# A change to a kernel

A Trainium2 kernel in Tile. Each change is traced through the code before it is run; then its result is given, and at the end why.

## The inputs

From the reference program:

~~~python
D_MODEL = 1024
BATCH = 1
SEQ = 256
DEPTH = 1
MEM_LEN = 256
D_MIX = D_MODEL
SSD_DIM = D_MIX // 2
SSD_HEAD_DIM = 64
SSD_HEADS = SSD_DIM // SSD_HEAD_DIM
SSD_GROUPS = 2
SSD_STATE = 64
CONV_K = 4
CHUNK = 128
SB_DIM = D_MIX - SSD_DIM
SB_HEAD_DIM = 64
SB_HEADS = SB_DIM // SB_HEAD_DIM
Q_BLOCK = 128
XA_HEADS = 4
XA_HEAD_DIM = 128
XA_DIM = XA_HEADS * XA_HEAD_DIM
D_FF = 4 * D_MODEL
EPS = 1e-5
GN = SSD_GROUPS * SSD_STATE
CONV_DIM = SSD_DIM + 2 * GN
IN_DIM = SSD_DIM + CONV_DIM + SSD_HEADS + 3 * SB_DIM
DEPTH_2 = 2
N_MIXERS = 2
N_CONV_LAYERS = (DEPTH_2 + N_MIXERS - 1) // N_MIXERS
N_NSA_LAYERS = DEPTH_2 // N_MIXERS
CONV_WIDTH = 31
N_HEADS = 16
HEAD_DIM = 64
N_KV = 4
GROUP = N_HEADS // N_KV
ROT_DIM = HEAD_DIM // 4
ROPE_THETA = 500000.0
CMP_LEN = 32
CMP_STRIDE = 16
CMP_HIDDEN = 256
SEL_LEN = 64
SEL_TOPK = 16
WINDOW = 512
D_FF_2 = 2816
FFN_CONV_WIDTH = 3
EPS_2 = 1e-6
PROJ_SIZES = (N_HEADS * HEAD_DIM,) + (N_KV * HEAD_DIM,) * 6 + (3 * N_HEADS,)
def setup_inputs(seed=0):
    out = dict(first_inputs(seed))
    for name, value in second_inputs(seed + 1).items():
        if name != "x":
            out[name + "_2"] = value
    return out
def setup_inputs(seed=0):
    import zlib
    import numpy as np
    out = dict(_drawn_inputs(seed))
    spreads = {}
    factors = {'conv_b': 3.416,
     'ssd_norm_g': 4.237,
     'sb_norm_g': 4.076,
     'norm_xa_g': 8.0,
     'norm_mem_g': 8.0,
     'norm_ff_g': 3.09,
     'conv_b_pw1_2': 3.88,
     'conv_ln_b_2': 4.075,
     'nsa_q_norm_2': 8.0,
     'nsa_kc_norm_2': 8.0,
     'nsa_ks_norm_2': 8.0,
     'nsa_kw_norm_2': 8.0,
     'nsa_pe_k_2': 8.0,
     'ffn_b_dw_2': 4.377}
    for name, (base, spread) in spreads.items():
        noise = np.random.default_rng([zlib.crc32(name.encode()), seed]).standard_normal(out[name].shape)
        drawn = base * np.exp(spread * noise) if base else spread * noise
        out[name] = __import__('jax').numpy.asarray(drawn.astype(out[name].dtype))
    for name, factor in factors.items():
        out[name] = (out[name] * factor).astype(out[name].dtype)
    return out
~~~

## The kernel

This version passes the check below. Parts that the changes do not touch are left out, as marked.

~~~python
import math
from contextlib import ExitStack
import numpy as np
import concourse.bass as bass
import concourse.tile as tile
from concourse import mybir
from concourse._compat import with_exitstack
F32 = mybir.dt.float32
F32R = mybir.dt.float32r
BF = mybir.dt.bfloat16
AF = mybir.ActivationFunctionType
ALU = mybir.AluOpType
AX = mybir.AxisListType
P = 128
T = 256
D = 1024
ND = 8
# ... lines 18 to 22 left out
NC4 = 8
NT2 = 8
NT1 = 4
FRONT_ORDER = "D0 X2 Z0 Q0 S0 X0 W0 Z1 W1 b0 L0 u2 u4 X1 u1 Q1 u0 Q2 L1 T0 E0 B0 G0 T1 u3 Y0 W4 G1 Y1 y0 b4 W2 W5 Q3 b1 W3 b2 V0 W6 y1 n0 W7 b3 b6 V1 b5 O1 b7 O3 O0 O2 a0 s0 N0 q0 w0 q1 o0 w1 w2 o1 w3 o2 o3"
NSA_ORDER = "W1 K1 W0 R1 G0 K0 H0 g0 p0 h0 R0 H1 n0 r0 C0 p1 n1 w0 h1 V0 w1 V1 c0 t0 r1 c1 p2 C1 u0 t1 n2 w2 r2 u1 c2 w3 o0 p3 t2 w4 o1 n3 u2 t3 r3 w5 o2 w6 o3 t4 c3 w7 t5 t6 o4 o5 u3 t7 o6 o7"
# ... lines 28 to 183 left out
def _offsets(items):
    o, out = 0, {}
    for name, n, *_ in items:
# ... lines 187 to 190 left out
_CONS = [("ident", P), ("ones", P), ("eps", 4), ("strict", P), ("tri", P), ("negtri", P), ("negone", P), ("blk", P), ("rot", P),
         ("cos", T), ("sin", T), ("cmpadd", 64), ("cmpmul", 64), ("pad", 2), ("sbmask", P), ("cmask", P)]
_COFF, _CN = _offsets(_CONS)
def _constants():
# ... lines 195 to 200 left out
    c["strict"] = i > j
    c["tri"] = i <= j
    c["negtri"] = -1.0 * (i >= j)
# ... lines 204 to 227 left out
    return np.concatenate([np.asarray(c[n], np.float32) for n, _ in _CONS], axis=1)
# ... lines 229 to 232 left out
def kernel_body(ctx: ExitStack, tc: tile.TileContext, x: bass.AP, mem: bass.AP, stream: bass.AP,
                           vecs: bass.AP, cons: bass.AP, out: bass.AP):
    nc = tc.nc
    cpool = ctx.enter_context(tc.tile_pool(name="cpool", bufs=1))
    wpool = ctx.enter_context(tc.tile_pool(name="wpool", bufs=1))
    apool = ctx.enter_context(tc.tile_pool(name="apool", bufs=1))
    spool = ctx.enter_context(tc.tile_pool(name="spool", bufs=2))
# ... lines 240 to 247 left out
    def mm(ps, l, r, start, stop, **kw):
        pe.matmul(ps, l, r, start=start, stop=stop, skip_group_check=True, **kw)
    masks = _COFF["sbmask"][0]
    ct = cpool.tile([P, masks], F32, name="ct")
    vt = cpool.tile([P, _VN], F32, name="vt")
    first = _COFF["strict"][0]
    idle = spool.tile([P, 2, T], BF, tag="t2", name="idle", bufs=NT2)
# ... lines 255 to 259 left out
    for key, width, _ in _PLAN:
# ... lines 261 to 265 left out
    def load_tokens(name, j):
        t = spool.tile([P, 2, T], F32, tag="t2", name="xin", bufs=NT2)
# ... lines 268 to 271 left out
    def con(name):
        o, n = _COFF[name]
        return ct[:, o:o + n]
# ... lines 275 to 277 left out
    ident, ones = con("ident"), con("ones")
    eps1, eps2, one, eps12 = (con("eps")[:, i:i + 1] for i in range(4))
# ... lines 280 to 284 left out
    def chunk(key, n):
# ... lines 286 to 288 left out
        act.activation(hi[:, :width], raw[:, :width], AF.Copy)
# ... lines 290 to 300 left out
    def up_pair(key, j, xs, mid=None):
        ps = up_bank([P, 2, T], "ps_" + key)
        if not any(x is xs for x in fed):
            fed.append(xs)
            ws = [chunk((key, 2 * j + i), P) for i in range(2)]
            for kt in range(0, ND, 2):
                for i in range(2):
                    for k in (kt, kt + 1):
                        mm_b(ps[:, i, :], ws[i], k, slice(None), xs, k, k == 0 and i == 0, k == ND - 1)
# ... lines 310 to 312 left out
        for i in range(2):
# ... lines 314 to 316 left out
            for kt in range(ND):
                mm_b(ps[:, i, :], w, kt, slice(None), xs, kt, kt == 0 and i == 0, kt == ND - 1)
        return ps
    def wide_pair(key, j, xs):
        ps = [bank([P, 2, T], "ps_" + key) for bank in (up_bank, ms_bank)]
# ... lines 322 to 338 left out
    def joined(dst, ps):
        act.activation(dst, ps[:, 1, :], AF.Copy)
# ... lines 341 to 356 left out
    class Acc:
# ... lines 358 to 360 left out
        def part(self, b, ws, xs, kx, last):
            for i in range(2):
                o = 2 * b + i
                for kt in range(2):
                    mm_b(self.b[b][:, i, :], ws[kt], 0, slice(P * o, P * o + P), xs, kx + kt,
# ... lines 366 to 375 left out
    def split(xs, sl, src):
        act.activation(xs.h[sl], src, AF.Copy)
        dve.tensor_sub(xs.l[sl], src, xs.h[sl].bitcast(F32))
    def pair_tile():
        t = apool.tile([P, ND, 2, T], F32R, tag="x", name="x", bufs=2)
# ... lines 381 to 383 left out
    def u_tile():
        t = apool.tile([P, 2, 2, T], F32R, tag="c4", name="us", bufs=NC4)
        return W(t[:, 0], t[:, 1])
    def rs_of(ss, n, eps, name, rows=P):
        r = spool.tile([P, T], F32, tag="rs", name=name, bufs=3)
# ... lines 389 to 391 left out
    def rt(r):
        return r.row() if isinstance(r, Norm) else r
    def rb(r, n=2):
        return rt(r)[:, None, :].to_broadcast([P, n, T])
    def square_sum(pairs, gain=None):
        sq = []
        for p, h2 in enumerate(pairs):
            sq.append(spool.tile([P, 2, T], F32, tag="t2", name="sq", bufs=NT2))
# ... lines 400 to 411 left out
    class Norm:
        def __init__(self, gain, eps, name="x", n=ND):
            self.xs = pair_tile()
            self.gain, self.eps, self.n, self.rs, self.pairs = gain, eps, n, None, []
        def feed(self, p, h2):
            for i in range(2):
                g = vec(self.gain, 2 * p + i)
                s = (slice(None), 2 * p + i)
                act.activation(self.xs.h[s], h2[:, i, :], AF.Copy, scale=g)
                dve.scalar_tensor_tensor(self.xs.l[s], h2[:, i, :], g, self.xs.h[s].bitcast(F32),
                                         op0=ALU.mult, op1=ALU.subtract)
            self.pairs.append(h2)
        def row(self):
            if self.rs is None:
# ... lines 426 to 428 left out
                self.rs = rs_of(ss, P * self.n, self.eps, "rs")
            return self.rs
    def tok_col(row):
        row = rt(row)
        ps = ms_bank([P, 2], "ps_col")
# ... lines 434 to 437 left out
        return c
    def v_cols(key, j, xs, col, v, ws=()):
        ps = up_bank([P, 2, 256], "ps_v")
        for hf in range(2):
            w = ws[hf] if hf < len(ws) else chunk((key, 2 * j + hf), 256)
            for t in range(2):
                for kt in range(4):
                    mm_a(ps[:, t, :], xs, 4 * hf + kt, slice(P * t, P * t + P), w, kt, slice(None),
                         hf == 0 and kt == 0 and t == 0, hf == 1 and kt == 3)
        if isinstance(col, Norm):
            col = tok_col(col)
        for t in range(2):
            act.activation(v[:, t, 256 * j:256 * j + 256], ps[:, t, :], AF.Copy, scale=col[:, t:t + 1])
        return col
    def new_h(name="hT"):
        return apool.tile([P, ND, T], F32, tag="hT", name=name)
    def dump(h):
        for t in range(2):
            for q in range(4):
                ps = ms_bank([P, 256], "ps_t")
                for i in range(2):
                    pe.transpose(ps[:, P * i:P * i + P], h[:, 2 * q + i, P * t:P * t + P], ident)
                ot = spool.tile([P, 256], F32, tag="t2", name="ot", bufs=NT2)
                act.activation(ot, ps, AF.Copy)
                nc.sync.dma_start(out[0, P * t:P * t + P, 256 * q:256 * q + 256], ot)
    mn = Norm("g_mem", eps1)
    wxv = [chunk(("xv", 0), 256)]
    nc.scalar.dma_start(ct[:, :first], cons[:, :first])
    mem_in += [load_tokens("memT", j) for j in range(1, 4)]
    wxv.append(chunk(("xv", 1), 256))
    for j in range(4):
        mn.feed(j, mem_in[j])
    ms_ = mn.xs
    kv = apool.tile([P, 2, 4, T], F32, tag="b8", name="kv")
    kxT = kv[:, 0]
    vx = kv[:, 1].rearrange("p (a b) t -> p a (b t)", a=2)
    col = v_cols("xv", 0, ms_, mn, vx, wxv)
    v_cols("xv", 1, ms_, col, vx)
    hT = new_h()
    for j in range(4):
        load(hT[:, 2 * j:2 * j + 2, :].rearrange("p a t -> p (a t)"), ("xT", j))
    nm = Norm("g_mix", eps1)
    for j in range(4):
        nm.feed(j, hT[:, 2 * j:2 * j + 2, :])
    xs, rs = nm.xs, nm
    for j in range(2):
        ps = up_pair("xk", j, ms_)
        dve.tensor_mul(kxT[:, 2 * j:2 * j + 2, :], ps, rb(mn))
        if j == 0:
            nc.sync.dma_start(vt[:, 16:], vecs[:, 16:])
        else:
            nc.sync.dma_start(ct[:, first:], cons[:, first:masks])
            mt = spool.tile([P, 2, P], F32, tag="t1", name="mt", bufs=NT1)
            nc.sync.dma_start(mt, cons[:, masks:].rearrange("p (a b) -> p a b", a=2))
    identb = cpool.tile([P, P], BF, name="identb")
    dve.tensor_copy(identb, ident)
    sbm = cpool.tile([P, 3, P], BF, name="sbm")
    pool.memset(sbm, 0.0)
    dve.tensor_copy(sbm[:, 0, :], mt[:, 0, :])
    dve.tensor_copy(sbm[:, 2, :], mt[:, 0, :])
    cmb = cpool.tile([P, 2, P], BF, name="cmb")
    dve.tensor_copy(cmb, mt[:, 1:2, :].to_broadcast([P, 2, P]))
    def squares_four(y):
        sq = [spool.tile([P, 2, T], F32, tag="t2", name="sq", bufs=NT2) for _ in range(2)]
        for p in range(2):
            act.activation(sq[p], y[:, 2 * p:2 * p + 2, :], AF.Square)
        return folded(*sq)
    def norm_four(y, sq, gain, eps, dst, k0):
        ss = ms_bank([P, T], "ss4")
        mm(ss, ones, sq, True, True)
        r = rs_of(ss, 512, eps, "rs4")
        for i in range(4):
            dve.scalar_tensor_tensor(y[:, i, :], y[:, i, :], vec(gain, i), r, op0=ALU.mult, op1=ALU.mult)
            split(dst, (slice(None), k0 + i), y[:, i, :])
    def four(name):
        return apool.tile([P, 4, T], F32, tag="c4", name=name, bufs=NC4)
    xc4 = four("xc4")
    xbc = spool.tile([P, 2, T], F32, tag="bcm", name="xbc", bufs=1)
    xc = [xc4[:, i, :] for i in range(4)] + [xbc[:, i, :] for i in range(2)]
    dt = spool.tile([P, 2, 8], F32, tag="dt", name="dt", bufs=1)
# ... lines 518 to 525 stand in the diff
        xp = spool.tile([P, 2, T + 3], F32, tag="xpad", name="xpad", bufs=2)
        pool.memset(xp[:, :, 0:3], 0.0)
        dve.tensor_mul(xp[:, :, 3:], ps, rb(rs))
        for i in range(2):
            f = 2 * j + i
            act.activation(xc[f], xp[:, i, 3:], AF.Identity, scale=vec("conv_w", 4 * f + 3), bias=vec("conv_b", f))
            for k in range(3):
                dve.scalar_tensor_tensor(xc[f], xp[:, i, k:k + T], vec("conv_w", 4 * f + k), xc[f],
                                         op0=ALU.mult, op1=ALU.add)
    def dt_raw(_):
        wdt = chunk(("dt", 0), 8)
        pdt = ms_bank([8, T], "pdt")
        for kt in range(ND):
            mm_b(pdt, wdt, kt, slice(0, 8), xs, kt, kt == 0, kt == ND - 1)
        st["dtr"] = dtr = spool.tile([8, T], F32, tag="t1", name="dtr", bufs=NT1)
        dve.tensor_mul(dtr, pdt, rt(rs)[0:8])
        dve.tensor_scalar(dtr, dtr, vec("dt_b")[0:8], None, op0=ALU.add)
    def dt_steps(_):
        pdt2 = ms_bank([P, 2, 8], "pdt2")
        for t in range(2):
            pe.transpose(pdt2[:, t, :], st["dtr"][:, P * t:P * t + P], ident[0:8, 0:8])
        act.activation(dta, pdt2, AF.Abs)
        fn(dta, dta, AF.Exp, scale=-1.0)
        fn(dta, dta, AF.Ln, bias=one)
# ... lines 550 to 555 stand in the diff
        ps = up_pair("z", j, xs)
        dve.tensor_mul(st["zs"][:, 2 * j:2 * j + 2, :], ps, rb(rs))
    def silu(i):
        c2 = xbc if i == 2 else xc4[:, 2 * i:2 * i + 2, :] if i < 2 else st["zs"][:, 2 * i - 6:2 * i - 4, :]
        fn(c2, c2, AF.Silu)
    def xdt_of(c):
        if "xdt" not in st:
            st["xdt"] = apool.tile([P, 2, 8, 64], F32, tag="c4", name="xdt", bufs=NC4)
        ps = acc_bank([P, 8, 64], "xt")
        for f in range(4):
# ... lines 566 to 577 stand in the diff
        pe.transpose(pb, xc[4][:, 0:P], ident)
        bm = spool.tile([P, P], F32, tag="t1", name="bm", bufs=NT1)
        act.activation(bm, pb, AF.Copy)
        xds = spool.tile([P, 8, 64], F32, tag="t2", name="xds", bufs=NT2)
        dve.tensor_mul(xds, st["xdt"][:, 0], st["dec", 0][:, :, P - 1:P].to_broadcast([P, 8, 64]))
# ... lines 583 to 590 stand in the diff
            dve.tensor_copy(ab_[:, :, g, :], dta[:, 1, 4 * g:4 * g + 4, None].to_broadcast([P, 4, 64]))
        pe_ = acc_bank([P, 4, P], "eac")
        for j in range(4):
            mm(pe_[:, j, :], ab_[:, j].rearrange("p a b -> p (a b)"), con("tri"), j == 0, True)
        st["cme"] = cme = spool.tile([P, 4, P], F32, tag="t2", name="cme", bufs=NT2)
        fn(cme, pe_, AF.Exp)
        dve.tensor_mul(cme, cme, xc[5][:, None, P:T].to_broadcast([P, 4, P]))
    def grams(c):
        cb = spool.tile([P, 2, P], F32, tag="t1", name="cb", bufs=NT1)
        d = st["dec", c]
        for g in range(2):
            r = slice(64 * g, 64 * g + 64)
            pc = ms_bank([P, P], "pc")
            mm(pc, xc[4][r, P * c:P * c + P], xc[5][r, P * c:P * c + P], True, True)
            dve.tensor_mul(cb[:, g, :], pc, con("tri"))
        for g in range(2):
            dve.tensor_mul(d[:, 4 * g:4 * g + 4, :], d[:, 4 * g:4 * g + 4, :], cb[:, g:g + 1, :].to_broadcast([P, 4, P]))
    def scan(c):
        if not c:
            st["py"] = [acc_bank([P, 2, T], "py%d" % i) for i in range(2)]
        for hd in range(8):
            f, u = divmod(hd, 2)
            g = hd // 4
# ... lines 614 to 621 stand in the diff
        dve.tensor_mul(xc4[:, 2 * p:2 * p + 2, :], xc4[:, 2 * p:2 * p + 2, :], st["zs"][:, 2 * p:2 * p + 2, :])
        if p:
            st["sq"] = squares_four(xc4)
    def ssd_norm(_):
        norm_four(xc4, st["sq"], "g_ssd", eps1, ya, 0)
    def residual(acc, h, nm=None, bias=None):
        hn = h
        for p in range(4):
            s = slice(2 * p, 2 * p + 2)
            if bias is None:
                dve.tensor_add(hn[:, s, :], acc.b[p], h[:, s, :])
            else:
                for i in range(2):
                    dve.scalar_tensor_tensor(hn[:, 2 * p + i, :], acc.b[p][:, i, :], vec(bias, 2 * p + i),
                                             h[:, 2 * p + i, :], op0=ALU.add, op1=ALU.add)
            if nm is not None:
                nm.feed(p, hn[:, s, :])
        return hn
    def sb_value(j):
        if "v" not in st:
# ... lines 642 to 659 stand in the diff
        fn(ab, ab, AF.Exp, scale=-1.0)
        fn(ab, ab, AF.Ln, bias=one)
        sp = spool.tile([P, 3, P], F32, tag="sb_p", name="sb_p")
        dve.scalar_tensor_tensor(sp, ps, 0.0, ab, op0=ALU.max, op1=ALU.add)
        parts = W(*[spool.tile([P, 3, P], F32R, tag="t2", name="sb_" + p, bufs=NT2) for p in "hl"])
        split(parts, slice(None), sp)
        st["zt", hd] = ps, sp, parts
    def sb_breaks(hd):
        ps, sp, parts = st["zt", hd]
        mm(ps, negtri, parts.h, False, False)
        mm(ps, negtri, parts.l, False, False)
        mm(ps[:, 1, :], con("negone"), sp[:, 2, :], False, True)
        st["w", hd] = w = spool.tile([P, 3, P], F32, tag="t2", name="sb_w", bufs=NT2)
        fn(w, ps, AF.Exp)
    def sb_out(i):
        po = ms_bank([P, T], "po")
        for u in range(2):
            r = slice(64 * u, 64 * u + 64)
            c = slice(128 * i + 64 * u, 128 * i + 64 * u + 64)
            w = st["w", 2 * i + u]
            mm(po[r, :], st["v"][:, 0, c], w[:, 0:2, :], True, False)
            mm(po[r, P:T], st["v"][:, 1, c], w[:, 2, :], False, True)
        act.activation(st["oT"][:, i, :], po, AF.Copy)
    def wo_first(_):
        st["acc"] = Acc("wo")
        st["acc"].add(("wo", 0), ya, 0)
    def sb_squares(_):
        st["sq"] = squares_four(st["oT"])
    def mixed(_):
        norm_four(st["oT"], st["sq"], "g_sb", eps1, ya, 4)
        st["acc"].add(("wo", 2), ya, 2)
        st["acc"].last(("wo", 4), ya, 4, ya, 6)
        st["nm"] = Norm("g_xa", eps1)
        residual(st["acc"], hT, st["nm"])
    sc = 1.0 / math.sqrt(128.0)
    def xa_query(j):
        if not j:
            st["qx"], st["ox"] = four("qx"), pair_tile()
        ps = up_pair("xq", j, st["nm"].xs)
        dve.tensor_mul(st["qx"][:, 2 * j:2 * j + 2, :], ps, rb(st["nm"]))
    def xa_weights(hd):
        ps = acc_bank([P, 2, T], "xl")
        for t in range(2):
            mm(ps[:, t, :], st["qx"][:, hd, P * t:P * t + P], kxT[:, hd, :], t == 0, True)
        nmx = spool.tile([P, 2], F32, tag="nmx", name="nmx")
        dve.tensor_reduce(nmx, ps, axis=AX.X, op=ALU.max)
        dve.tensor_scalar(nmx, nmx, -sc, None, op0=ALU.mult)
        e = spool.tile([P, 2, T], F32, tag="t2", name="xe", bufs=NT2)
        sm = spool.tile([P, 2], F32, tag="xsm", name="xsm")
        for t in range(2):
            fn(e[:, t, :], ps[:, t, :], AF.Exp, bias=nmx[:, t:t + 1], scale=sc, accum_out=sm[:, t:t + 1])
        dve.reciprocal(sm, sm)
        for t in range(2):
            dve.tensor_scalar(e[:, t, :], e[:, t, :], sm[:, t:t + 1], None, op0=ALU.mult)
        st["e", hd] = e
    def xa_out(hd):
        e, ox = st["e", hd], st["ox"]
        pt = up_bank([P, 2, T], "xpt")
        for m in range(2):
            for t in range(2):
                pe.transpose(pt[:, m, P * t:P * t + P], e[:, t, P * m:P * m + P], ident)
        et = spool.tile([P, 2, T], F32, tag="t2", name="xet", bufs=NT2)
        act.activation(et, pt, AF.Copy)
        po = ms_bank([P, T], "xpo")
        for m in range(2):
            mm(po, vx[:, m, P * hd:P * hd + P], et[:, m, :], m == 0, m == 1)
        s = (slice(None), hd)
        act.activation(ox.h[s], po, AF.Copy)
        dve.tensor_sub(ox.l[s], po, ox.h[s].bitcast(F32))
    steps = {"X": xbc_pair, "D": dt_raw, "S": dt_steps, "Z": gate, "u": silu, "T": xdt_of, "L": decay, "B": state,
             "E": reads, "G": grams, "Y": scan, "y": gated, "n": ssd_norm, "V": sb_value, "Q": sb_query,
             "W": sb_weights, "b": sb_breaks, "O": sb_out, "s": sb_squares, "a": wo_first, "N": mixed,
             "q": xa_query, "w": xa_weights, "o": xa_out}
    for step in FRONT_ORDER.split():
        steps[step[0]](int(step[1]))
    ox = st["ox"]
    acc = Acc("xo")
    acc.last(("xo", 0), ox, 0, ox, 2)
    nm = Norm("g_ff", eps1)
    hT = residual(acc, hT, nm)
    xs, rs = nm.xs, nm
    acc = Acc("ff2")
    pend = None
    for j in range(NF1 // 2 + 1):
        if j < NF1 // 2:
            ps = wide_pair("ff1", j, xs)
            rt(rs)
            r = spool.tile([P, 2, T], F32, tag="t2", name="fr", bufs=NT2)
            for i in range(2):
                joined(r[:, i, :], ps[i])
            dve.scalar_tensor_tensor(r, r, 0.0, rb(rs), op0=ALU.max, op1=ALU.mult)
            u = spool.tile([P, 2, T], F32, tag="t2", name="fu", bufs=NT2)
            act.activation(u, r, AF.Square)
            us = u_tile()
            split(us, slice(None), u)
# ... lines 755 to 759 left out
    gg = cpool.tile([P, 8], F32, name="gg")
    ones_e = spool.tile([P, P], F32, tag="t1", name="ones_e", bufs=NT1)
    dve.tensor_scalar(ones_e, ones, EPS2, None, op0=ALU.mult)
    dve.tensor_mul(gg, vec("g_fin", 0, 8), vec("g_m0", 0, 8))
    class Norm2(Norm):
        def __init__(self):
            self.xs, self.rs, self.pairs = pair_tile(), None, []
        def feed(self, p, h2):
            for i in range(2):
                f = 2 * p + i
                act.activation(self.xs.h[:, f, :], h2[:, i, :], AF.Copy, scale=gg[:, f:f + 1])
                dve.scalar_tensor_tensor(self.xs.l[:, f, :], h2[:, i, :], gg[:, f:f + 1], self.xs.h[:, f, :].bitcast(F32),
                                         op0=ALU.mult, op1=ALU.subtract)
            self.pairs.append(h2)
        def row(self):
            if self.rs is None:
# ... lines 776 to 780 left out
                self.rs = rs_of(ssb, D, eps12, "rsb")
                self.ra = rs_of(ssa, D, eps1, "ra1")
            return self.rs
        def h(self):
            for f in range(ND):
                dve.scalar_tensor_tensor(hT[:, f, :], hT[:, f, :], vec("g_fin", f), self.ra, op0=ALU.mult, op1=ALU.mult)
    nm2 = nm = Norm2()
    hT = residual(acc, hT, nm)
    xs, rs = nm.xs, nm
    cv = {}
    def dft_load():
        raw, _ = raw_chunk(("dft", 0))
# ... lines 793 to 797 left out
        act.activation(hi[:, :512], raw[:, :512], AF.Copy)
# ... lines 799 to 801 left out
        cv["g"] = spool.tile([P, 2, P], F32, tag="rs", name="ginv", bufs=3)
        act.activation(cv["g"], raw[:, 512:768].rearrange("p (m n) -> p m n", m=2), AF.Copy)
        cv["v"] = apool.tile([P, 2, D], F32, tag="b8", name="spec")
        cv["raw"], cv["taps"] = raw, taps
    def tap_spectra(m, b):
        s = slice(512 * b, 512 * b + 512)
        ps = up_bank([P, 512], "ps_sp")
        mm(ps, cv["raw"][0:32, 768 + P * m:768 + P * m + P], cv["taps"][0:32, s], True, True)
        act.activation(cv["v"][:, m, s], ps, AF.Copy)
    def project(key):
        kind, b = key
        cv[key] = ps = [acc_bank([P, 512], "ps_pw%d" % t) for t in range(2)]
        cv["b", key] = bb = spool.tile([P, 512], F32, tag="bb", name="bb", bufs=2)
        off = offs["b_pw1", 0][0] + 512 * b + D * (kind == "g")
        row = stream[off:off + 512]
        nc.sync.dma_start(bb, bass.AP(row.tensor, row.offset, [[0, P], [1, 512]]))
        for k in range(4):
# ... lines 819 to 821 left out
            for t in range(2):
                for kt in range(2):
                    mm_a(ps[t], xs, 2 * k + kt, slice(P * t, P * t + P), w, kt, slice(None),
# ... lines 825 to 829 left out
    def biased(key, t):
        y = spool.tile([P, 512], F32, tag="t2", name="pw", bufs=NT2)
        dve.scalar_tensor_tensor(y, cv[key][t], cv["col"][:, t:t + 1], cv["b", key], op0=ALU.mult, op1=ALU.add)
# ... lines 833 to 837 left out
    def glu(b):
        if not b:
            ut = apool.tile([P, 2, 2, D], F32R, tag="x", name="ut", bufs=2)
            cv["u"] = W(ut[:, 0], ut[:, 1])
        for t in range(2):
            y = biased(("a", b), t)
            dve.tensor_mul(y, y, cv["s", b][t])
            split(cv["u"], (slice(None), t, slice(512 * b, 512 * b + 512)), y)
    def forward(b, t, banks):
        s = slice(512 * b, 512 * b + 512)
        u = cv["u"]
        for m in range(2):
# ... lines 850 to 855 left out
            q = apool.tile([P, 512], F32, tag="c4", name="sq", bufs=NC4)
            dve.scalar_tensor_tensor(q, ps, con("pad")[:, m:m + 1], cv["v"][:, m, s], op0=ALU.add, op1=ALU.mult)
# ... lines 858 to 863 left out
            cv["st", t] = spool.tile([P, 2, 6], F32, tag="bst", name="bst")
        dve.bn_stats(cv["st", t][:, b, :], ps)
    def normed(t):
# ... lines 867 to 871 left out
        dve.scalar_tensor_tensor(r[:, 1:2], mv[:, 0:1], -1.0, r[:, 0:1], op0=ALU.mult, op1=ALU.mult)
        for b in range(2):
            y = spool.tile([P, 512], F32, tag="t2", name="yn", bufs=NT2)
            if b == 1 - t:
                dve.tensor_scalar(y, cv["y", b, t], mv[:, 0:1], r[:, 0:1], op0=ALU.subtract, op1=ALU.mult)
# ... lines 877 to 885 left out
    def activated(p):
        y = spool.tile([P, 2, T], F32, tag="t2", name="ya", bufs=NT2)
        for i in range(2):
            f = 2 * p + i
            fn(y[:, i, :], cv["t", p][:, i, :], AF.Silu, scale=vec("ln_g", f), bias=vec("ln_b", f))
            split(ys, (slice(None), f), y[:, i, :])
# ... lines 892 to 925 left out
    xs, rs = nm.xs, nm
    def ffn_up(lay, j, xs, rs, us):
        wd, bd = "w_dw%d" % lay, "b_dw%d" % lay
        ps = wide_pair("up%d" % lay, j, xs)
        a = spool.tile([P, 2 + T], F32, tag="t1", name="fa", bufs=NT1)
        pool.memset(a[:, 0:2], 0.0)
        joined(a[:, 2:], ps[0])
        dve.tensor_mul(a[:, 2:], a[:, 2:], rt(rs))
        vv = spool.tile([P, T], F32, tag="t1", name="fv", bufs=NT1)
        joined(vv, ps[1])
        dve.tensor_mul(vv, vv, rt(rs))
        c = spool.tile([P, T], F32, tag="t1", name="fc", bufs=NT1)
        act.activation(c, a[:, 2:], AF.Identity, scale=vec(wd, 3 * j + 2), bias=vec(bd, j))
        for k in range(2):
            dve.scalar_tensor_tensor(c, a[:, k:k + T], vec(wd, 3 * j + k), c, op0=ALU.mult, op1=ALU.add)
        fn(c, c, AF.Silu)
        dve.tensor_mul(c, c, vv)
        split(us, (slice(None), j % 2), c)
    def conv_ffn(lay, xs, rs, add, last):
        n, u = NF2 // 2, {}
        for j in range(n + 1):
            if j < n:
                u[j] = u_tile()
                for i in range(2):
                    ffn_up(lay, 2 * j + i, xs, rs, u[j])
# ... lines 951 to 955 left out
    conv_ffn(0, xs, rs, lambda j, u: acc.add(("dn0", 2 * j), u, 0),
# ... lines 957 to 959 left out
    xs, rs = nm.xs, nm
    kh = apool.tile([P, 4, 2, T], F32R, tag="b8", name="kh")
    kl = [apool.tile([P, 2, 2, T], F32R, tag="c4", name="kl%d" % u, bufs=NC4) for u in range(2)]
    halves = (slice(0, 64), slice(64, 128))
    for u in range(2):
        pool.memset(kl[u][halves[1 - u]].bitcast(F32), 0.0)
    def head_norm(src, gain, y, n=2 * T):
        sq = spool.tile([P, 2, T], F32, tag="t2", name="hsq", bufs=NT2).rearrange("p a t -> p (a t)")[:, :n]
        act.activation(sq, src, AF.Square)
        ps = ms_bank([P, 2 * T], "hms")[:, :n]
        mm(ps, con("blk"), sq, True, True)
        fn(sq, ps, AF.Ln, bias=eps2)
        fn(sq, sq, AF.Exp, scale=-0.5)
        dve.scalar_tensor_tensor(y, src, vec(gain) if isinstance(gain, str) else gain, sq, op0=ALU.mult, op1=ALU.mult)
        return y
    def rope(y):
        pr = ms_bank([P, 2, T], "rot")
        mm(pr, con("rot"), y, True, True)
        t1 = spool.tile([P, 2, T], F32, tag="t2", name="rt", bufs=NT2)
        dve.tensor_mul(t1, pr, rb(con("sin")))
        t2 = spool.tile([P, 2, T], F32, tag="t2", name="rt2", bufs=NT2)
        dve.tensor_mul(t2, y, rb(con("cos")))
        dve.tensor_add(t1, t1, t2)
        return t1
    def windows(key, pen):
        ps = up_pair(key, 0, xs)
        kc = spool.tile([P, 2, T], F32, tag="t2", name="kc", bufs=NT2)
        dve.tensor_mul(kc, ps, rb(rs))
        x2 = apool.tile([P, 4, T], F32, tag="c4", name="x2", bufs=NC4)
        pool.dma_start(x2[0:64, 1:4:2, :], kc[64:128])
        pool.dma_start(x2[64:128, 0:3:2, 0:T - 1], kc[0:64, :, 1:])
        act.activation(x2[0:64, 0:3:2, :], kc[0:64], AF.Copy)
        act.activation(x2[64:128, 1:4:2, 0:T - 1], kc[64:128, :, 1:], AF.Copy)
        zf = apool.tile([P, 16, 4, 15], F32, tag="c4", name="zf", bufs=NC4)
        xw = x2.rearrange("p g (n m w) -> p m g n w", m=8, w=2)[..., 0]
        for half in range(2):
            dve.tensor_add(zf[:, 8 * half:8 * half + 8], xw[:, :, :, half:half + 15],
                           vec(pen, 8 * half, 8)[:, :, None, None].to_broadcast([P, 8, 4, 15]))
        return zf.rearrange("p m g n -> p m (g n)")
    def hidden(wk, z):
        ps = acc_bank([P, 256], "pz")
# ... lines 1001 to 1005 left out
    def gated(ps):
        hs, hc = [spool.tile([60, 256], F32, tag="t1", name="hc", bufs=NT1) for _ in range(2)]
        act.activation(hs, ps[64:124], AF.Copy)
# ... lines 1009 to 1019 left out
    vn = apool.tile([P, 2, 2, T], F32, tag="c4", name="vn", bufs=NC4)
    def keys(a):
        kk, gain = (("nks", "g_ks"), ("nkw", "g_kw"))[a]
        ps = up_pair(kk, 0, xs)
        kr = spool.tile([P, 2, T], F32, tag="t2", name="kr", bufs=NT2)
        dve.tensor_mul(kr, ps, rb(rs))
# ... lines 1026 to 1028 left out
    def values(a):
        v_cols(("nvs", "nvw")[a], 0, xs, rs, vn[:, a])
    def key_parts(a):
        k = rope(st["y", a])
        for u, r in enumerate(halves):
            act.activation(kh[r, u:4:2, a, :], k[r], AF.Copy)
# ... lines 1035 to 1045 left out
    def n_gates():
        wg = chunk(("ng", 0), 48)
        pg = ms_bank([48, T], "pg")
        for kt in range(ND):
            mm_b(pg, wg, kt, slice(0, 48), xs, kt, kt == 0, kt == ND - 1)
        gt = spool.tile([48, T], F32, tag="t1", name="gt", bufs=NT1)
        dve.tensor_mul(gt, pg, rt(rs)[0:48])
# ... lines 1053 to 1063 left out
    dve.tensor_scalar(gq, vec("g_q"), -0.125, None, op0=ALU.mult)
    cadd = con("cmpadd").rearrange("p (t n) -> p t n", t=2)
    cmul = con("cmpmul").rearrange("p (t n) -> p t n", t=2)
    qn8 = {}
    qq = {}
    def n_project(j):
        ps = up_pair("nq", j, xs)
        qn8[j] = spool.tile([P, 2, T], F32, tag="t2", name="qraw", bufs=NT2)
        dve.tensor_mul(qn8[j], ps, rb(rs))
# ... lines 1073 to 1075 left out
    def n_rope(j):
        qq[j] = apool.tile([P, 2, 2, T], F32R, tag="c4", name="qq", bufs=NC4)
        q = rope(qn8[j])
        for u, r in enumerate(halves):
            act.activation(qq[j][r, :, u, :], q[r], AF.Copy)
# ... lines 1081 to 1084 left out
    def n_weights(i):
        gp, qp, gsel = i // 4, qq[i // 2][:, i % 2], g_of(i)
        es = []
        for t in range(2):
# ... lines 1089 to 1091 left out
            if t == 0:
                e = spool.tile([P, 2, 2, n], F32, tag="t2", name="ne0", bufs=NT2)
            else:
                e = apool.tile([P, 2, 2, n], F32, tag="c4", name="ne1", bufs=NC4)
# ... lines 1096 to 1111 left out
            for u in range(2):
                for a in range(2):
                    pool.tensor_scalar(e[:, u, a, :], e[:, u, a, :], sm2[:, u, a:a + 1], 0.0, op0=ALU.mult, op1=ALU.add)
            es.append(e)
        return es
    def n_cmp(j):
# ... lines 1118 to 1123 left out
        ec = spool.tile([P, 2, 4, 32], F32, tag="t1", name="ec", bufs=NT1)
        dve.tensor_sub(ec, cadd[:, :, None, :].to_broadcast([P, 2, 4, 32]), pc)
# ... lines 1126 to 1128 left out
        dve.tensor_sub(ecv, ecv, mx[:, :, None].to_broadcast([P, 8, 32]))
        fn(ec, ec, AF.Exp)
        dve.tensor_mul(ec, ec, cmul[:, :, None, :].to_broadcast([P, 2, 4, 32]))
# ... lines 1132 to 1138 left out
        dve.tensor_mul(ecv, ecv, sm[:, :, None].to_broadcast([P, 8, 32]))
        return ec
    def n_turn(es):
        pts = []
        for t in range(2):
            for kt in range(t + 1):
# ... lines 1145 to 1148 left out
                s = spool.tile([P, 4, P], F32, tag="t2", name="nps", bufs=NT2)
                act.activation(s, pt, AF.Copy)
                pts.append((t, kt, s))
        return pts
    def n_turn_cmp(ec):
# ... lines 1154 to 1156 left out
        ect = spool.tile([P, T], F32, tag="t1", name="ect", bufs=NT1)
        dve.tensor_copy(ect, pct)
        return ect
    def n_out(i, pts, ect):
# ... lines 1161 to 1169 left out
        sl = (slice(None), i)
        act.activation(ot.h[sl], po, AF.Copy)
        dve.tensor_sub(ot.l[sl], po, ot.h[sl].bitcast(F32))
    def cmp_keys(hk):
# ... lines 1174 to 1178 left out
        act.activation(kcr, pk, AF.Copy)
        y = head_norm(kcr, "g_kc", kcr, 60)
        for g in range(4):
            r = slice(64 * (g % 2), 64 * (g % 2) + 64)
# ... lines 1183 to 1195 left out
    st = {}
# ... lines 1197 to 1221 left out
    xs, rs = nm.xs, nm
    htok = apool.tile([P, 2, D], F32, tag="b8", name="htok")
    for t in range(2):
        for q in range(2):
# ... lines 1226 to 1228 left out
            act.activation(htok[:, t, 512 * q:512 * q + 512], ps.rearrange("p a b -> p (a b)"), AF.Copy)
    ob = [acc_bank([P, 512], "ob%d" % i) for i in range(4)]
    def add(j, u):
        ws = [chunk(("dn1", 2 * j + kt), D) for kt in range(2)]
        last = j == NF2 // 2 - 1
        for t in range(2):
            for q in range(2):
                for kt in range(2):
                    mm_a(ob[2 * t + q], u, kt, slice(P * t, P * t + P), ws[kt], 0, slice(512 * q, 512 * q + 512),
                         j == 0 and kt == 0, last and kt == 1)
                if last:
                    o_ = htok[:, t, 512 * q:512 * q + 512]
                    dve.tensor_add(o_, ob[2 * t + q], o_)
                    nc.sync.dma_start(out[0, P * t:P * t + P, 512 * q:512 * q + 512], o_)
    conv_ffn(1, xs, rs, add, lambda j, a, b: (add(j, a), add(j + 1, b)))
_OUTS = [((1, 256, 1024), "float32")]
def _layout(I):
    I = {n: np.asarray(a) for n, a in I.items()}
    total = sum(P * w for _, w, _ in _PLAN)
    stream = np.empty(total, np.float32)
    o = 0
    for _, width, f in _PLAN:
        stream[o:o + P * width].reshape(P, width)[...] = f(I)
        o += P * width
    vecs = np.concatenate([np.asarray(f(I)).reshape(P, n) for _, n, f in _VECS], axis=1)
# ... lines 1254 to 1273 left out
~~~

## The check

Each version is built for the chip and then run in the instruction-level simulator with its race detector on. The run must end, and the outputs must be finite and agree with the reference within bounds. A version can fail by a data race, a semaphore race, a deadlock, NaN or inf, wrong values, a read of memory that it has not written, or a refusal by the build. The simulator fills memory that was never written with NaN and refuses most reads of bytes that still belong to an earlier tile. Tile gives a tile its slot at its first write; tiles of one tag take their slots in the order in which the code first writes them, while other ready work may be reordered; a deadlock over slots is found when the kernel is built.

## Change 1, to the kernel above

~~~diff
--- before.py
+++ after.py
@@ -518,8 +518,11 @@
     dta = spool.tile([P, 2, 8], F32, tag="dta", name="dta", bufs=1)
     an = spool.tile([P, 8], F32, tag="an", name="an", bufs=1)
     ya = pair_tile()
-    negtri = cpool.tile([P, P], F32R, name="negtri")
+    early = spool.tile([P, 512], F32R, tag="bb", name="early", bufs=2)
+    negtri, strict = early[:, 0:P], early[:, P:2 * P]
     pool.tensor_copy(negtri, con("negtri"))
+    pool.tensor_copy(strict, con("strict"))
+    dtp = [early[:, 2 * P + 16 * i:2 * P + 16 * i + 16].rearrange("p (t h) -> p t h", t=2) for i in range(2)]
     st = {}
     def xbc_pair(j):
         ps = up_pair("xbc", j, xs)
@@ -550,6 +553,8 @@
         dve.scalar_tensor_tensor(dt, pdt2, 0.0, dta, op0=ALU.max, op1=ALU.add)
         fn(an, vec("a_log", 0, 8), AF.Exp)
         dve.scalar_tensor_tensor(dta, dt, -1.0, an[:, None, :].to_broadcast([P, 2, 8]), op0=ALU.mult, op1=ALU.mult)
+        dve.tensor_copy(dtp[0], dta)
+        dve.tensor_sub(dtp[1], dta, dtp[0].bitcast(F32))
     def gate(j):
         if not j:
             st["zs"] = four("zs")
@@ -566,12 +571,14 @@
             pe.transpose(ps[:, 2 * f:2 * f + 2, :].rearrange("p a b -> p (a b)"), xc[f][:, P * c:P * c + P], ident)
         dve.tensor_mul(st["xdt"][:, c], ps, dt[:, c, :, None].to_broadcast([P, 8, 64]))
     def decay(c):
-        ra = apool.tile([P, 8, P], F32, tag="c4", name="ra", bufs=NC4)
-        dve.tensor_mul(ra, con("tri")[:, None, :].to_broadcast([P, 8, P]), dta[:, c, :, None].to_broadcast([P, 8, P]))
+        ra = [apool.tile([P, 8, P], F32R, tag="c4", name="ra", bufs=NC4) for _ in range(2)]
+        for r_, a in zip(ra, dtp):
+            dve.tensor_mul(r_, con("tri")[:, None, :].to_broadcast([P, 8, P]), a[:, c, :, None].bitcast(F32).to_broadcast([P, 8, P]))
         st["dec", c] = d = apool.tile([P, 8, P], F32, tag="c4", name="dec", bufs=NC4)
         for g in range(2):
             ps = acc_bank([P, 4, P], "seg")
-            mm(ps, con("strict"), ra[:, 4 * g:4 * g + 4, :], True, True)
+            for i in range(2):
+                mm(ps, strict, ra[i][:, 4 * g:4 * g + 4, :], i == 0, i == 1)
             fn(d[:, 4 * g:4 * g + 4, :], ps, AF.Exp)
     def state(_):
         pb = ms_bank([P, P], "pb")
@@ -583,8 +590,11 @@
         pst = ms_bank([P, 4, 64], "pst")
         for g in range(2):
             mm(pst[64 * g:64 * g + 64], bm[:, 64 * g:64 * g + 64], xds[:, 4 * g:4 * g + 4, :], True, True)
-        st["prev"] = prev = spool.tile([P, 4, 64], F32, tag="t1", name="prev", bufs=NT1)
-        act.activation(prev, pst, AF.Copy)
+        st["prev"] = prev = spool.tile([P, 2, 4, 64], F32, tag="t2", name="prev", bufs=NT2)
+        pool.memset(prev, 0.0)
+        for g in range(2):
+            r = slice(64 * g, 64 * g + 64)
+            act.activation(prev[r, g], pst[r], AF.Copy)
     def reads(_):
         ab_ = spool.tile([P, 4, 2, 64], F32, tag="t2", name="abc", bufs=NT2)
         for g in range(2):
@@ -614,8 +624,7 @@
             o_ = st["py"][f // 2][64 * u:64 * u + 64, f % 2, P * c:P * c + P]
             mm(o_, st["xdt"][:, c, hd, :], st["dec", c][:, hd, :], c == 0 and f % 2 == 0, c == 0)
             if c:
-                r = slice(64 * g, 64 * g + 64)
-                mm(o_, st["prev"][r, hd % 4, :], st["cme"][r, hd % 4, :], False, True)
+                mm(o_, st["prev"][:, g, hd % 4, :], st["cme"][:, hd % 4, :], False, True)
     def gated(p):
         for f in (2 * p, 2 * p + 1):
             dve.scalar_tensor_tensor(xc[f], xc[f], vec("d_skip", f), st["py"][p][:, f % 2, :], op0=ALU.mult, op1=ALU.add)
@@ -642,18 +651,21 @@
             st["v"] = apool.tile([P, 2, 512], F32, tag="c4", name="v1", bufs=NC4)
         st["col"] = v_cols("v", j, xs, st.get("col", rs), st["v"])
     def sb_query(i):
-        if "qT" not in st:
-            st["qT"], st["kT"], st["oT"] = four("qT"), four("kT"), four("oT")
+        if "kT" not in st:
+            st["kT"], st["oT"] = four("kT"), four("oT")
+        st["qT", i] = q = spool.tile([P, 2, T], F32, tag="t2", name="qT", bufs=NT2)
         ps = up_pair("qk", i, xs)
-        dve.scalar_tensor_tensor(st["qT"][:, i, :], ps[:, 0, :], 0.125, rt(rs), op0=ALU.mult, op1=ALU.mult)
+        for u in range(2):
+            r = slice(64 * u, 64 * u + 64)
+            pool.memset(q[slice(64 - 64 * u, 128 - 64 * u), u, :], 0.0)
+            dve.scalar_tensor_tensor(q[r, u, :], ps[r, 0, :], 0.125, rt(rs)[r], op0=ALU.mult, op1=ALU.mult)
         dve.tensor_mul(st["kT"][:, i, :], ps[:, 1, :], rt(rs))
     def sb_weights(hd):
         i, u = divmod(hd, 2)
-        r = slice(64 * u, 64 * u + 64)
-        qT, kT = st["qT"], st["kT"]
+        qT, kT = st["qT", i], st["kT"]
         ps = acc_bank([P, 3, P], "zt")
-        mm(ps[:, 0:2, :], kT[r, i, 0:P], qT[r, i, :], True, False)
-        mm(ps[:, 2, :], kT[r, i, P:T], qT[r, i, P:T], False, False)
+        mm(ps[:, 0:2, :], kT[:, i, 0:P], qT[:, u, :], True, False)
+        mm(ps[:, 2, :], kT[:, i, P:T], qT[:, u, P:T], False, False)
         mm(ps, identb, sbm, False, False)
         ab = spool.tile([P, 3, P], F32, tag="sb_a", name="sb_a")
         act.activation(ab, ps, AF.Abs)
~~~

### Trace

1. Hunks in order.
   - `negtri` moves from `cpool` into `early`, a [P,512] F32R tile on tag `bb` (2 slots). `strict` and the views `dtp` (two of [P,2,8]) share that tile.
   - `dt_steps` writes `dtp`.
   - `decay` uses two F32R `ra` tiles (tag `c4`, 8 slots) and two matmuls per half.
   - `prev` becomes [P,2,4,64], tag `t2` (8 slots), zero padded.
   - `scan` contracts over 128 rows.
   - `qT` becomes one [P,2,T] `t2` tile per head pair, zero padded. `sb_weights` contracts over 128 rows.

2. `early` layout: `negtri` is columns 0..127, `strict` 128..255, `dtp[0]` 256..271, `dtp[1]` 272..287. The views are disjoint and columns 288..511 are never read. Are the sources there? `nc.sync.dma_start(ct[:, first:], ...)` starts at the offset of `strict` and runs to `masks`, so both `strict` and `negtri` are loaded ahead of the two copies. The tile takes 2048 bytes, the same as `bb` [P,512] F32, so the tag does not grow. Its last reader is the `negtri` matmul of b7. The later `bb` tiles come from `project`, after the front loop, and none of the front work depends on them. Closed.

3. `dtp` values: S0 writes `dta`, then `dve.tensor_copy(dtp[0], dta)` rounds it and `tensor_sub(dtp[1], dta, dtp[0].bitcast(F32))` keeps the remainder. L0 and L1 come after S0 in `FRONT_ORDER`. The vector engine does not make a same-engine read after write safe by itself, as the Trainium skill's VectorE page states, but these are ordinary tile accesses whose dependencies Tile tracks. Closed.

4. `decay(0)`: `a[:, 0, :, None]` is [P,8,1], bitcast to the same 4-byte size and broadcast to [P,8,P]. `tri` is 0 or 1, so each product keeps the rounded value. Both matmul operands are F32R, written as F32R by their producers. For g=0, i=0 carries start and i=1 carries stop into one [P,4,P] bank (512 fp32, 2 KiB). g=1 takes another `acc_bank`. The sum is strict·(hi+lo)·tri, the old product. `strict` holds 0 and 1, so it loses nothing.

5. `c4` slots in order of first write: Z0 `zs`, Q0 `kT`, X0 `xc4`, L0 `ra`, `ra`, `dec0` (6 live). L0 ends with both `ra` dead, leaving 4. L1 adds `ra`, `ra`, `dec1` for 7. T0 then holds `zs`, `kT`, `xc4`, `dec0`, `dec1`, `xdt`: 6. V0 comes after Y1, when `dec0`, `dec1` and `xdt` are dead. `oT` is first written at O1. The peak is 7 of 8, since `qT` left this tag.

6. `state`: `pool.memset(prev, 0.0)` fills all 512 columns of 128 rows, then g=0 copies `pst[0:64]` to `prev[0:64, 0]` and g=1 copies `pst[64:128]` to `prev[64:128, 1]`. Shapes are [64,4,64] on both sides. The memset touches SBUF only, so GpSimd is legal. In `scan(1)`, hd=0 reads `prev[:, 0, 0, :]`, hd=3 `prev[:, 0, 3, :]`, hd=7 `prev[:, 1, 3, :]`. Rows of the other group are 0. Could 0 meet NaN in `cme`? `eac` is written for all 128 rows and 4 blocks, `xc[5]` for all rows, so every `cme` row is written. Its exponents are cumulative decays, at most 0, hence finite. The result equals the old half contraction.

7. Accumulation flags in `scan`: the first matmul still has start only for c==0 and even f. The c=1 matmul is `False, True` on the same 64 output rows as before, and only K grew. The clear that start performs goes by written quadrants and bank (the Trainium skill's PSUM page), so K has no part in it.

8. `sb_query(i)`: u=0 zeroes `q[64:128, 0]` and writes `q[0:64, 0]`; u=1 zeroes `q[0:64, 1]` and writes `q[64:128, 1]`. All four quarters are covered. `ps[r, 0, :]` is [64,256] and `rt(rs)[r]` [64,256], with one PSUM input and one SBUF input on the same start partition. In W5, hd=5 gives i=2, u=1: `kT[:, 2, 0:P]` against `q[:, 1, :]`; rows 0..63 meet zeros. Q2 precedes W4 and W5, Q1 precedes W2 and W3, Q3 precedes W6 and W7, Q0 precedes W0 and W1. `kT` rows are all written by the `tensor_mul`. Closed.

9. `t2` in code order.
   - After W1: h0, l0, h1, l1 (4). After b0: h1, l1, w0 (3).
   - Q1 and Q2 make 5. E0 adds `abc` then `cme` (peak 7, then 6).
   - B0 adds `xds` and `prev`: 8, then 7.
   - W4 adds h4 (8) and l4 (9). Does l4 wait for ever? Candidates to free a slot are h1 and l1, whose remaining readers are the `negtri` matmuls of b1. Those write bank zt1, already held, and need no new `t2` tile. They can be ordered ahead. Also G1 and Y1 free `cme` and `prev`; G1 needs one `t1` tile and an `ms_bank`, neither dependent on l4. No cycle there.

10. Further along, counting h/l pairs as freeable by their matmuls.
   - Before W5 the tiles not freeable so are w0, `q1`, `q2`, w4. h5 follows the W5 matmuls that end `q2`; then h5 and l5 make 5.
   - Q3 gives w0, w4, `q1`, `q3`. b1 adds w1. W3 ends `q1`. b2 adds w2: w0, w1, w2, w4, `q3` are 5. W6 adds h6, l6 for 7. y1's two `sq` also give 7 once those matmuls have run.
   - W7 ends `q3`. w3, w6, w5 reach 7, O1 frees two, and b7 adds w7 for 6.
   Does early matmul issue hold up? The earlier code already had w0, w1, w2, w4, h3, l3, h5, l5 (8) before W6 wrote two more, and it builds, so such freeing does occur.

11. Could `acc` banks close the cycle? The four `ob` banks held together show at least 4. At W4: zt1, py0, py1, zt4. At W5: zt1, py1, zt2, zt5, with zt4 ended by w4 and py0 by y0. w4 comes after l4 but before h2. W3 needs zt1 freed by w1, written after `q3`, which step 10 supplies. No wait points backward. The bodies of `folded` and the bank helpers are left out, so their own slot use is not counted.

12. Weighing: values, shapes and initialised rows all close. The riskiest new access is the first write of l4 in W4 with nine `t2` tiles live in code order; it is closed by `mm(ps, negtri, parts.h, False, False)` and its pair for `parts.l`, which end h1 and l1 without a new slot. The forecast is a pass, with a slot deadlock as the remaining risk.

Verdict before the run: it passes the check (chance of passing: 82 in 100).

### Result

The version passed the check. It also gave the right result on a Trainium2 chip.

## Why change 1 passed

A near version read memory that it had not written, or went out of bounds:

~~~text
RuntimeError: Attempt to read data for sbuf tensor kT_1023 (id: 129) accessed memory that's uninitialized
~~~

From that version to this one:

~~~diff
--- before.py
+++ after.py
@@ -652,5 +652,5 @@
         st["col"] = v_cols("v", j, xs, st.get("col", rs), st["v"])
     def sb_query(i):
-        if "qT" not in st:
+        if "kT" not in st:
             st["kT"], st["oT"] = four("kT"), four("oT")
         st["qT", i] = q = spool.tile([P, 2, T], F32, tag="t2", name="qT", bufs=NT2)
~~~

The easiest break was the lifetime of `kT`. This change stores each query tile under the tuple key `("qT", i)`, so the plain string `"qT"` is never a key of `st`. The line `if "kT" not in st:` is true only in Q0, since its body sets `st["kT"]`. All four calls then write slices `i` of one `kT`, which `sb_weights` reads as `kT[:, i, ...]`.

The near version kept `if "qT" not in st:`, true on every call. Q0, Q1, Q2 and Q3 each made a new `kT` and wrote only slice `i`. By `FRONT_ORDER`, W0 and W1 read slice 0 before Q1, and W4 reads slice 2 after Q2. W2 then reads slice 1 of the tile made in Q2, where only slice 2 was written. The message names `kT` as uninitialized. It does not name the instruction; W2 is likely the first in code order.

The deciding rule comes from the code and the message: a `not in st` guard must test a key its body sets, and the simulator refuses most reads of unwritten bytes.

The zero-padded contractions also hold. Each `q` has all four quarters written by `pool.memset(q[slice(64 - 64 * u, 128 - 64 * u), u, :], 0.0)` and the scaled write, and `pool.memset(prev, 0.0)` covers the other group's rows.

The trace in hindsight. The forecast was right. Step 8 came nearest to deciding it: it covered every quarter of `q` and said "`kT` rows are all written by the `tensor_mul`". It never quoted the guard that makes this one tile across Q0 to Q3, so the risk the near version shows was passed over. The recount agrees: 7 of 8 `c4` slots at the peak, nine `t2` tiles in code order at l4, views ending at column 287. The result settles the slot-deadlock doubt of steps 9 to 12, since the kernel built and ran. Step 11 admits that the bodies of `folded` and the bank helpers are left out; steps 9 and 10 also rested on Tile ordering the `negtri` matmuls early.

To carry over. When a change replaces one shared dictionary entry by per-index tuple keys, check every `not in st` guard that tested the old key: it must test a name its body still sets, or tiles filled slice by slice are made anew on each call.
